# A change to a kernel

A Trainium2 kernel in raw Bass. Each change is traced through the code before it is run; then its result is given, and at the end why.

## The inputs

From the reference program:

~~~python
D_MODEL = 1024
BATCH = 1
SEQ = 512
DEPTH = 2
BLOCK = 128
EPS = 1e-6
HEAD_DIM = 64
SB_HEADS = 8
SW_HEADS = 8
SW_KV_HEADS = 2
SW_GROUP = SW_HEADS // SW_KV_HEADS
WINDOW = 128
SB_WIDTH = SB_HEADS * HEAD_DIM
SW_Q_WIDTH = SW_HEADS * HEAD_DIM
SW_KV_WIDTH = SW_KV_HEADS * HEAD_DIM
EVEN_SPLITS = [SB_WIDTH, SB_WIDTH, SB_WIDTH, SW_Q_WIDTH, SW_KV_WIDTH, SW_KV_WIDTH]
EVEN_IN_WIDTH = sum(EVEN_SPLITS)
EVEN_OUT_WIDTH = SB_WIDTH + SW_Q_WIDTH
REL_BUCKETS = 32
REL_MAX_DIST = 128
MLA_HEADS = 16
MLA_NOPE_DIM = 64
MLA_ROPE_DIM = 32
MLA_V_DIM = 64
MLA_Q_RANK = 384
MLA_KV_RANK = 256
MLA_DOWN_WIDTH = MLA_Q_RANK + MLA_KV_RANK + MLA_ROPE_DIM
ROPE_THETA = 10000.0
FFN_HIDDEN = -(-8 * D_MODEL // (3 * 256)) * 256
N_EVEN = (DEPTH + 1) // 2
N_ODD = DEPTH // 2
F32 = jnp.float32
DEPTH_2 = 1
MIX_DIM = D_MODEL
RWKV_HEADS = 8
RWKV_HEAD_DIM = 64
RWKV_DIM = RWKV_HEADS * RWKV_HEAD_DIM
LORA_W = 64
LORA_A = 64
LORA_G = 128
DIFF_HEADS = 4
DIFF_HEAD_DIM = 64
Q_BLOCK = 128
def setup_inputs(seed=0):
    out = dict(first_inputs(seed))
    for name, value in second_inputs(seed + 1).items():
        if name != "x":
            out[name + "_2"] = value
    return out
def setup_inputs(seed=0):
    import zlib
    import numpy as np
    out = dict(_drawn_inputs(seed))
    spreads = {}
    factors = {'even_sinks': 2.958,
     'mla_q_norm': 8.0,
     'mla_kv_norm': 7.014,
     'k_k_2': 8.0,
     'ln_x_b_2': 5.959,
     'lambda_q1_2': 4.301,
     'lambda_k1_2': 4.157,
     'lambda_q2_2': 5.789,
     'conv_b_2': 3.486}
    for name, (base, spread) in spreads.items():
        noise = np.random.default_rng([zlib.crc32(name.encode()), seed]).standard_normal(out[name].shape)
        drawn = base * np.exp(spread * noise) if base else spread * noise
        out[name] = __import__('jax').numpy.asarray(drawn.astype(out[name].dtype))
    for name, factor in factors.items():
        out[name] = (out[name] * factor).astype(out[name].dtype)
    return out
~~~

## The kernel

This version passes the check below. Parts that the changes do not touch are left out, as marked.

~~~python
from contextlib import ExitStack
import math
import numpy as np
import concourse.bass as bass
from concourse import mybir
F32 = mybir.dt.float32
F32R = mybir.dt.float32r
BF16 = mybir.dt.bfloat16
I32 = mybir.dt.int32
ACT = mybir.ActivationFunctionType
ALU = mybir.AluOpType
AX = mybir.AxisListType
P = 128
SEQ = 512
# ... lines 15 to 27 left out
BL = 32
UW = 2048
CONST_COLS = {}
def constants():
# ... lines 32 to 34 left out
    def put(name, a):
        full = np.zeros((P, a.shape[1]), np.float32)
# ... lines 37 to 137 left out
def build(nc, d, out, scratch, stages):
# ... lines 139 to 155 left out
    with ExitStack() as ctx:
        def sb(name, shape, dt=F32):
            return ctx.enter_context(nc.sbuf_tensor(name, shape, dt))
        def sem(name):
            return ctx.enter_context(nc.semaphore(name))
        banks = ctx.enter_context(nc.psum_tensor("banks", [P, 8 * 512], F32))
        bank = [banks[:, 512 * i:512 * (i + 1)] for i in range(8)]
# ... lines 163 to 171 left out
        with nc.sbuf_tensor("under_split", [P, 2 * KT * SEQ], F32) as under_split:
            pass
        XH = sb("XH", [P, KT, SEQ], F32R)
        XL = sb("XL", [P, KT, SEQ], F32R)
# ... lines 176 to 179 left out
        with nc.sbuf_tensor("under_arena", [P, ARENA], F32R) as under_arena:
# ... lines 181 to 185 left out
        ident = C("ident")
# ... lines 187 to 276 left out
        ot_ready = sem("ot_ready")
        ot_turned = sem("ot_turned")
        ot_hi = sem("ot_hi")
# ... lines 280 to 297 left out
        sub_rstd = sem("sub_rstd")
# ... lines 299 to 320 left out
        inv_out = sem("inv_out")
        inv_in = sem("inv_in")
        inv_solved = sem("inv_solved")
        inv_back = sem("inv_back")
        inv_late = sem("inv_late")
# ... lines 326 to 332 left out
        rw_tok = sem("rw_tok")
# ... lines 334 to 393 left out
        def sb_out(t):
            if t == 3:
                return XH[:, t, :], XL[:, t, :]
# ... lines 397 to 451 left out
        shift = RT[:, 2:5, :]
        raw_a, raw_b = (w_raw[:, (first["mix_out"] + i) % 2, :] for i in range(2))
        Ak = raw_a.rearrange("p (a b) -> p a b", b=CH)
        Asub = raw_b[:, 0:1024].rearrange("p (a b) -> p a b", b=BL)
        XTs = raw_b[:, 1024:2048].rearrange("p (a b) -> p a b", b=BL)
        Xs = Asub
        Xc = XTs
        otok_d = under_split[:, 6144:8192].rearrange("p (a b) -> p a b", b=512)
        outer = NS.rearrange("p a b -> p (a b)")
        taken[0] = base2
        KV = region(512, 2, 4, CH)
        KKtok = region(512, 2, 4, CH)
        Tc = region(3 * 4 * CH, 3, 4 * CH)
        Toff = region(4 * BL, 4, BL)
        taken[0] = base2 + 4096
# ... lines 467 to 469 left out
        XTbd = [x.rearrange("p (a b) -> p a b", b=P) for x in (under_split[:, 4096:6144], late_xt)]
# ... lines 471 to 487 left out
        ssd = small[:, 138:154]
# ... lines 489 to 493 left out
        subg = small[:, 158:159]
# ... lines 495 to 517 left out
        OT_TILES = {"even": 4, "mla": 8, "mix2": 4}
        OT_AT = {"even": 4, "mla": 0, "mix2": 4}
# ... lines 520 to 525 left out
        ATT["diff"] = dict(groups=causal_groups(), heads=8, dv=128,
                           q=lambda h: qd[0:66, h, :], k=lambda h: kd[0:66, h, :],
                           v=lambda h, j: vd[j][:, 128 * (h // 2):128 * (h // 2) + 128], scale=0.125, mask=True)
# ... lines 529 to 532 left out
        for s in stages:
            ot_base[s] = n_ot
            n_ot += {"even": 4, "mla": 8, "mix2": 4}.get(s, 0)
        turn_base = {"mix2": 0}
# ... lines 537 to 565 left out
        def x_ready(name, p):
            return {"even": (turned_out, 1 + p + 1), "ffn0": (lin_free, out_tiles("even") + p + 1),
                    "mla": (down_added, down_base["ffn0"] + p + 1), "ffn1": (lin_free, out_tiles("mla") + p + 1),
                    "pre": (down_added, down_base["ffn1"] + p + 1), "post": (lin_free, out_tiles("mix2") + p + 1),
# ... lines 570 to 619 left out
        def latent_pair(pp):
# ... lines 621 to 623 left out
            return XH[:, slot, :], XL[:, slot, :]
# ... lines 625 to 636 left out
            return x[:, 0:2 * P * tiles].rearrange("p (k s) -> p k s", k=2)
        def chunk(n):
            return slice(n * CH, (n + 1) * CH)
        def base_of(h):
# ... lines 641 to 646 stand in the diff
            return 2 * (t // 2) + r
        def quarter(q):
            return slice(BL * q, BL * (q + 1))
        def pairs(x):
# ... lines 651 to 653 left out
        def two_banks(b, at=0):
            both = banks[:, 512 * b:512 * (b + 2)].rearrange("p (e x) -> p e x", e=2)
# ... lines 656 to 662 left out
        def XT(c):
            return XTbd[c // 4][:, 4 * (c % 4):4 * (c % 4) + 4, :]
# ... lines 665 to 670 left out
        inv = nc.dram_tensor("inverse_blocks", (3, P, BL * BL), F32, kind="Internal").ap()
# ... lines 672 to 689 left out
        def _(sp):
            sp.dma_start(con[:, 0:2 * P], d["const_cols"][:, 0:2 * P]).then_inc(setup_loaded, 16)
            sp.dma_start(vrow[:, :, :], d["vec_rows"].rearrange("(a p) n -> p a n", p=P)).then_inc(setup_loaded, 16)
            def load(slot, src):
                kt, n = src.shape[1], src.shape[2]
                dst = w_raw[:, slot, 0:kt * n].rearrange("p (t n) -> p t n", n=n)
                sp.dma_start(dst, src).then_inc(w_loaded[slot], 16)
            def load_plain(u):
                if u >= 2:
                    sp.wait_ge(w_lo_ready, u - 1)
                load(u % 2, units[u][1])
            def by_block(i):
                return inv[i].rearrange("(n q) (r j) -> q r n j", q=4, j=BL)
            def inverse_blocks():
                sp.wait_ge(rw_ak, 4)
                for q in range(4):
                    sp.dma_start(by_block(0)[q], Ak[quarter(q), :, quarter(q % 2)]).then_inc(inv_out, 16)
                sp.wait_ge(inv_out, 64)
                sp.dma_start(Asub.rearrange("p a b -> p (a b)"), inv[0]).then_inc(inv_in, 16)
# ... lines 709 to 722 stand in the diff
            def load_x(f):
                sp.dma_start(xtok[:, :, P * f:P * (f + 1)],
                             d["x"][0].rearrange("(a p) n -> p a n", p=P)[:, :, P * f:P * (f + 1)])\
                    .then_inc(x_loaded[min(f, KT - 2)], 16)
# ... lines 727 to 730 left out
            sp.dma_start(*half_unit(0)).then_inc(w_first, 16)
            for f in range(1, 4):
                load_x(f)
            sp.dma_start(*half_unit(1)).then_inc(w_loaded[0], 16)
# ... lines 735 to 737 left out
            sp.dma_start(con[:, 2 * P:nconst], d["const_cols"][:, 2 * P:nconst]).then_inc(consts_loaded, 16)
            u = 2
            while u < NU:
                stage = units[u][0]
                if stage.endswith("_up"):
# ... lines 743 to 745 left out
                    with sp.Fori(1, HT // 2) as i:
                        for c, w in enumerate((gate, up)):
                            sp.wait_ge(w_lo_ready, i * 2 + (u + c - 1))
                            load((u + c) % 2, w[:, bass.ds(i * 256, 256)].rearrange("(t p) n -> p t n", p=P))
                    u += HT
                elif stage.startswith("ffn"):
# ... lines 752 to 754 left out
                    with sp.Fori(1, 5) as i:
                        for c in range(2):
                            sp.wait_ge(w_lo_ready, i * 2 + (u + c - 1))
# ... lines 758 to 761 left out
                else:
                    if u == first["mix_out"]:
                        inverse_blocks()
                        sp.wait_ge(rw_al, 2)
                    if u == first["mix_out"] + 1:
                        sp.wait_ge(rw_t, NCH)
                    load_plain(u)
                    u += 1
            for t in range(ST):
                rows = slice(P * t, P * (t + 1))
                for n in range(2):
                    if t == ST - 1 and n == 1:
                        sp.wait_ge(normed_out, KT + 1)
                    else:
                        sp.wait_ge(out_added, 2 * t + n + 1)
                    cols = slice(512 * n, 512 * (n + 1))
                    sp.dma_start(out[0][rows, cols], fin[:, t, cols]).then_inc(stored, 16)
            sp.wait_ge(stored, 16 * 2 * ST)
        @block.gpsimd
        def _(pool):
# ... lines 782 to 798 left out
            pool.dma_start(sinks, d["even_sinks"].broadcast_to([P, 8])).then_inc(side_loaded, 16)
# ... lines 800 to 806 left out
            for n in range(16):
# ... lines 808 to 810 left out
                pool.tensor_tensor(weights, weights, wrinv[:, n % 4, :].unsqueeze(2).broadcast_to([P, 2, 256 - lo]),
                                   ALU.mult).then_inc(wn_w, 1)
            for s in stages:
                if s == "ffn0":
                    pool.wait_ge(sb_olo, 4)
                    pool.dma_start(posb.bitcast(I32), d["positions"].broadcast_to([P, SEQ])).then_inc(pos_loaded, 16)
                if s in ("ffn0", "ffn1"):
                    sum_squares(s)
                    if s == "ffn1":
                        pool.dma_start(lamv[:, 0:256], d["lambdas"].broadcast_to([P, 256])).then_inc(side_loaded, 16)
                if s == "ffn2":
                    sum_squares("post")
                    at = vcol["ln_ffn_post_2"]
                    gains = d["vec_rows"][at:at + KT, :].rearrange("a p -> (a p)").unsqueeze(0)
                    pool.wait_ge(normed_out, KT)
                    pool.dma_start(gain_row, gains.broadcast_to([P, D])).then_inc(side_loaded, 16)
# ... lines 827 to 835 left out
                if s == "mix2":
# ... lines 837 to 858 left out
                    pool.memset(XTbd[0], 0.0).then_inc(rw_zero, 1)
                    pool.wait_ge(inv_in, 16)
# ... lines 861 to 872 left out
                    pool.tensor_copy(Xs, XTs.rearrange("p a b -> p b a")).then_inc(inv_solved, 1)
# ... lines 874 to 910 left out
        def _(act):
# ... lines 912 to 927 left out
            def square(j, src, scale):
                if j >= 3:
                    act.wait_ge(sq_used, summed(j - 2))
                act.activation(squares[:, j % 3, :], src, ACT.Square, scale=scale).then_inc(sq_ready, 1)
# ... lines 932 to 935 left out
            def high(name, p):
                k = tile_at(name, p)
                act.wait_ge(*x_ready(name, p))
                act.activation(XH[:, k, :], X[:, k, :], ACT.Copy, scale=gain_of(name, k)).then_inc(norm_hi, 1)
# ... lines 940 to 947 left out
            def up_split():
# ... lines 949 to 951 left out
                act.activation(w_hi[:, u % 2, :], w_raw[:, u % 2, :], ACT.Copy).then_inc(w_hi_ready, 1)
            def turned_kept(k):
                act.wait_ge(turned, 10 + k + 1)
                act.activation(X[:, k, :], bank[TURN_BANK[k]][:, :], ACT.Copy).then_inc(turned_out, 1)
            def own_split(u):
# ... lines 957 to 959 left out
                act.activation(own_hi, w_raw[:, u % 2, :], ACT.Copy).then_inc(w_hi_ready, 1)
            def reciprocal_root(name, to=rstd, eps=epsb[:, 0:1]):
                act.wait_ge(ss_ready, norm_use[name] + 1)
                link(act.activation(to, bank[7][:, :], ACT.Ln, bias=eps))
                act.activation(to, to, ACT.Exp, scale=-0.5).then_inc(rstd_ready, 1)
            def attention(name, between=lambda n: None):
                A = ATT[name]
                groups, g0, h0 = A["list"], A["g0"], A["h0"]
                def evacuate(n):
# ... lines 969 to 974 left out
                    act.activation(PTb[:, g % 2, lo:hi], bank[3 + g % 2][:, lo:hi], ACT.Copy).then_inc(at_pt, 1)
                for n, (h, gi, tiles) in enumerate(groups):
# ... lines 977 to 983 left out
                    for i, k0, nk, c in tiles:
                        last = act.activation(Pb[:, g % 3, c:c + P * nk], src[:, c:c + P * nk], ACT.Exp,
                                              bias=negm[:, hh % 2, i:i + 1],
                                              scale=A["scale"],
# ... lines 988 to 993 left out
            def latent_attention(half):
                A = ATT[f"mla{half}"]
                groups, g0 = A["list"], A["g0"]
                def evacuate(n):
# ... lines 998 to 1003 left out
                    act.activation(PTm[:, g % 4, lo:hi], bank[3 + g % 2][:, lo:hi], ACT.Copy).then_inc(at_pt, 1)
                def pair_high(p):
                    act.wait_ge(at_o, g0 + 6 * p + 6)
                    pp = 4 * half + p
                    act.activation(latent_pair(pp)[0], bank[5 + pp % 2][:, :], ACT.Copy).then_inc(ot_hi, 1)
# ... lines 1009 to 1026 left out
            def banded_attention():
                def evacuate(n):
# ... lines 1029 to 1032 left out
                    act.activation(PTw[:, n % 4, 0:2 * P * tiles], bank[n % 2][:, 0:2 * P * tiles],
                                   ACT.Copy).then_inc(wn_pt, 1)
# ... lines 1035 to 1053 left out
            def even_out_high(m):
                t, at = EVEN_OUT[m]
                act.wait_ge(wn_o, 8 if m < 2 else 16)
                act.activation(XH[:, 4 + t, :], bank[at][:, :], ACT.Copy).then_inc(ot_hi, 1)
# ... lines 1058 to 1067 left out
            def query_key_high(n):
                act.wait_ge(lin_free, lin_base["even"] + n + 1)
                act.activation(under_arena[:, sb_tile(n)], arena[:, sb_tile(n, True)], ACT.Copy).then_inc(sb_round, 1)
# ... lines 1071 to 1092 left out
            def out_pair(t):
# ... lines 1094 to 1096 left out
                act.activation(sb_out(t)[0], bank[SBOUT][:, :], ACT.Copy).then_inc(sb_ohi, 1)
# ... lines 1098 to 1112 left out
            def even():
                high("even", 0)
                act.wait_ge(w_first, 16)
                act.activation(w_hi[:, 0, 0:1024], w_raw[:, 0, 0:1024], ACT.Copy).then_inc(w_hi_ready, 1)
# ... lines 1117 to 1119 left out
                act.activation(w_hi[:, 0, 1024:2048], w_raw[:, 0, 1024:2048], ACT.Copy).then_inc(w_hi_ready, 1)
# ... lines 1121 to 1126 left out
                for t in range(ST):
                    act.activation(xtok[:, t, :], xtok[:, t, :], ACT.Square,
                                   scale=1.0 / 32, accum_out=xsq[:, t:t + 1]).then_inc(sq_ready, 1)
# ... lines 1130 to 1141 left out
            def ffn_hidden_split(s, u0, j):
                for c in range(2):
                    k = 2 * j + c
                    to = XH[:, k % 4, :] if j else early_hi[:, c, :]
                    act.activation(to, hid[:, k, :], ACT.Copy).then_inc(hs_hi, 1)
            def ffn(s):
# ... lines 1148 to 1150 left out
                def up_high(i, last=False):
# ... lines 1152 to 1156 left out
                    act.activation(w_hi[:, (u0 + 1) % 2, :], w_raw[:, (u0 + 1) % 2, :], ACT.Copy).then_inc(w_hi_ready, 1)
                def body(i):
# ... lines 1159 to 1170 left out
                    else:
                        act.wait_ge(w_loaded[u0 % 2], i * 16 + 16 * (u0 // 2 + 2))
                        act.wait_ge(g_ready, i * 2 + (h0 + 2))
                        act.activation(w_hi[:, u0 % 2, :], w_raw[:, u0 % 2, :], ACT.Copy).then_inc(w_hi_ready, 1)
# ... lines 1175 to 1203 left out
                with act.Fori(0, 4) as i:
                    for c in range(2):
# ... lines 1206 to 1208 left out
                        act.activation(w_hi[:, slot, :], w_raw[:, slot, :], ACT.Copy).then_inc(w_hi_ready, 1)
                        for e in range(2):
                            act.activation(XH[:, 2 * c + e:2 * c + e + 1, :],
                                           hid[:, bass.ds(i * 4 + (4 + 2 * c + e), 1), :], ACT.Copy).then_inc(hs_hi, 1)
# ... lines 1213 to 1222 left out
                if s == "ffn2":
                    for t in range(ST):
                        for n in range(2):
                            i = 2 * t + n
                            act.wait_ge(down_ready, down_base["ffn2"] + i + 1)
                            act.activation(junk[i], bank[i][:, :], ACT.Square, scale=1.0 / 32,
# ... lines 1229 to 1231 left out
                        act.activation(frstd[:, t:t + 1], frstd[:, t:t + 1], ACT.Exp, scale=-0.5).then_inc(rstd_ready, 1)
            def mla():
# ... lines 1234 to 1246 left out
                for k in range(3):
                    act.wait_ge(xh_free, xh_freed["mla"] + k + 1)
                    act.activation(XH[:, k, :], cq[:, k, :], ACT.Copy, scale=gain_of("q", k)).then_inc(norm_hi, 1)
                reciprocal_root("q", to=rstd1)
                L += 6
                for half in range(2):
                    for u in tok_units(f"mla_q{half}"):
                        split(u + 1)
                        for t in range(4):
                            h = 4 * (u - first[f"mla_q{half}"]) + t
                            act.wait_ge(lin_ready, L + h + 1)
                            act.activation(qc[0:64, h, :], bank[(L + h) % 4][0:64, :], ACT.Copy).then_inc(lin_act, 1)
# ... lines 1259 to 1261 left out
                        if half == 0 and u == first["mla_q0"]:
                            for i in range(2):
                                act.wait_ge(kv_normed, i + 1)
                                act.wait_ge(xh_free, xh_freed["mla"] + 3 + i + 1)
                                act.activation(XH[:, 3 + i, :], cq[:, 3 + i, :], ACT.Copy).then_inc(norm_hi, 1)
                    L += 8
                    for u in tok_units(f"mla_kv{half}"):
                        split(u + 1)
                        for t in range(4):
                            act.wait_ge(lin_ready, L + t + 1)
                            act.activation(kc[0:64, 2 * t, :], bank[(L + t) % 4][0:64, :], ACT.Copy).then_inc(lin_act, 1)
                    if half == 0:
                        act.wait_ge(krope_ready, 1)
                        act.activation(kc[64:128, :, :], krope[64:128, :].unsqueeze(1).broadcast_to([64, 8, SEQ]),
                                       ACT.Copy).then_inc(krope_spread, 1)
# ... lines 1277 to 1279 left out
            def mix2():
                act.wait_ge(gains_ready, 1)
                feed("pre")
                L = lin_base["mix2"]
# ... lines 1284 to 1291 left out
                act.activation(rstd1, rstd1, ACT.Exp, scale=-0.5).then_inc(first_rstd, 1)
                reciprocal_root("pre", eps=eps2)
                for u in rw:
                    if u > rw[1]:
                        split(u + 1)
                    for t in range(2):
                        j = 2 * (u - rw[0]) + t
                        act.wait_ge(lin_free, L + j + 1)
                        act.activation(rwkv_tile(j), shift[:, j % 3, :], ACT.Identity,
                                       scale=mu1[:, j:j + 1]).then_inc(lin_act, 1)
# ... lines 1302 to 1313 left out
                for t in range(4):
                    if t >= 1:
                        act.wait_ge(rw_keys, t)
                    act.activation(RT[:, 1, :], kk[:, t, :], ACT.Square, scale=V("k_k_2", t)).then_inc(rw_sqs, 1)
                    if t >= 1:
                        act.wait_ge(rw_rk, t)
                    act.activation(RT[:, 3, :], aa[:, t, :], ACT.Identity, scale=V("k_a_2", t),
# ... lines 1321 to 1324 left out
                    act.activation(RT[:, 2, :], RT[:, 4, :], ACT.Exp, scale=DS)
                    act.activation(RT[:, 4, :], RT[:, 4, :], ACT.Exp, scale=-DS)
                    act.activation(RT[:, 0, :], RT[:, 0, :], ACT.Exp, scale=-DS).then_inc(rw_exp, 1)
# ... lines 1328 to 1330 left out
                    link(act.activation(RT[:, 1, :], RT[:, 1, :], ACT.Ln, scale=2.0 ** 30))
                    act.activation(RT[:, 1, :], RT[:, 1, :], ACT.Exp, scale=-0.5, bias=epsb[:, 2:3]).then_inc(rw_rn, 1)
                act.wait_ge(rw_facl, 1)
                act.activation(fac[:, :, 0:NCH - 1], facl[:, :, 0:NCH - 1], ACT.Exp, scale=-DS)
                act.wait_ge(rw_rk, 4)
                attention("diff")
                def off_diagonal(c):
# ... lines 1338 to 1340 left out
                    for h in range(2):
                        r = quarter(2 * h + 1)
                        m = act.activation(Toff[r, :, :], pairs(off_block(c)[r, :]), ACT.Copy, scale=-1.0)
                    m.then_inc(rw_tl, 1)
                def values_by_token(c):
                    act.wait_ge(rw_turn, 2 * c + 1)
                    if c >= 2:
                        act.wait_ge(rw_y, c - 1)
                    act.activation(VAtok[:, c % 2, :, :, :].rearrange("p a t d -> p (a t d)"), bank[6][:, :],
                                   ACT.Copy).then_inc(rw_tok, 1)
                def keys_by_token(c):
                    act.wait_ge(rw_turn, 2 * c + 2)
# ... lines 1353 to 1375 stand in the diff
                    act.activation(U, compact(1, 4 * CH), ACT.Copy).then_inc(rw_uc, 1)
                    if c == NCH - 1:
                        split(first["mix_out"])
                    if c + 1 < NCH:
                        off_diagonal(c + 1)
                        keys_by_token(c + 1)
                        values_by_token(c + 1)
# ... lines 1383 to 1386 left out
                def group_rstd(t):
# ... lines 1388 to 1390 left out
                    link(act.activation(XiT[:, t % 2, :], bank[VAR[t % 2]][:, :], ACT.Ln, scale=1.0 / 64,
                                        bias=epsb[:, 3:4]))
                    act.activation(XiT[:, t % 2, :], XiT[:, t % 2, :], ACT.Exp, scale=-0.5).then_inc(gn_rstd, 1)
                def group_high(t):
                    act.wait_ge(gn_out, t + 1)
                    act.activation(XH[:, t, :], Xi[:, t % 2, :], ACT.Copy).then_inc(gn_hi, 1)
# ... lines 1397 to 1416 left out
            for s in stages:
                {"even": even, "mla": mla, "mix2": mix2}.get(s, lambda: ffn(s))()
        @block.vector
        def _(dve):
# ... lines 1421 to 1432 left out
            def low(name, p):
                k = tile_at(name, p)
                dve.wait_ge(norm_hi, split_base[name] + p + 1)
                dve.scalar_tensor_tensor(XL[:, k, :], X[:, k, :], gain_of(name, k), XH[:, k, :].bitcast(F32),
                                         ALU.mult, ALU.subtract).then_inc(norm_lo, 1)
            def columns(n):
                dve.wait_ge(rcol_turned, n)
                link(dve.tensor_copy(rcol.unsqueeze(2), bank[5][:, :].rearrange("p (a b) -> p a b", b=P)[:, :, 0:1]))
            def attention(name, between=lambda n: None):
                A = ATT[name]
                groups, g0, h0 = A["list"], A["g0"], A["h0"]
                last_gi = len(A["groups"]) - 1
                def maxima(n):
# ... lines 1446 to 1456 left out
                    dve.tensor_scalar(negm[:, hh % 2, i0:i1 + 1], rowmax[:, hh % 2, i0:i1 + 1], -A["scale"], None,
                                      ALU.mult).then_inc(at_m, 1)
                def head_end(h):
# ... lines 1460 to 1462 left out
                    if h == 7:
                        dve.wait_ge(at_on, hh)
                    link(dve.reciprocal(rinv, rsum[:, hh % 2, :]))
                    if h % 2:
                        link(dve.tensor_scalar(rinv, rinv, lam[:, 2:3], None, ALU.mult))
                    o = bank[5 + hh % 2][:, 0:4 * dv].rearrange("p (i v) -> p i v", v=dv)
                    r = rinv.unsqueeze(2).broadcast_to([P, 4, dv])
                    dst = otok_d[:, :, 128 * (h // 2):128 * (h // 2) + 128]
                    if h % 2:
                        dst = odt
                    dve.tensor_tensor(dst, o, r, ALU.mult).then_inc(at_on, 1)
                def difference(h):
                    full = otok_d[:, :, 128 * (h // 2):128 * (h // 2) + 128]
                    dve.wait_ge(at_on, h0 + h + 1)
                    link(dve.tensor_tensor(full, full, odt, ALU.subtract))
                def squared(h):
                    full = otok_d[:, :, 128 * (h // 2):128 * (h // 2) + 128]
                    link(dve.tensor_tensor(odt, full, full, ALU.mult))
                def square_sum(h):
                    last = dve.tensor_reduce(ssd[:, 4 * (h // 2):4 * (h // 2) + 4], odt, AX.X, ALU.add)
                    if h == 7:
                        last.then_inc(sub_sum, 1)
                    else:
                        link(last)
# ... lines 1487 to 1498 left out
            def banded_attention():
                def maxima(n):
# ... lines 1501 to 1505 left out
                    if i < 2:
                        dve.tensor_copy(Sw[:, n % 2, :, 256:257], two_heads(nsinks, pair).unsqueeze(2))
# ... lines 1508 to 1526 left out
            def even_out_low(m):
                t, at = EVEN_OUT[m]
                dve.wait_ge(ot_hi, ot_base["even"] + m + 1)
                dve.tensor_tensor(XL[:, 4 + t, :], bank[at][:, :], XH[:, 4 + t, :].bitcast(F32),
# ... lines 1531 to 1574 left out
            def even():
# ... lines 1576 to 1590 left out
                for u in tok_units("even_qkv"):
                    split(u + 1)
                    j = u - first["even_qkv"]
                    if j == 0:
                        for t in range(ST):
                            dve.wait_ge(sq_ready, t + 1)
                            dve.tensor_scalar(sq_acc[:, P * t:P * (t + 1)], ident, xsq[:, t:t + 1], None, ALU.mult)\
# ... lines 1598 to 1697 left out
            def ffn(s):
# ... lines 1699 to 1711 left out
                def body(i):
# ... lines 1713 to 1736 left out
                    for c in range(2):
# ... lines 1738 to 1744 left out
                        dve.tensor_tensor(hid[:, bass.ds(i * 2 + c, 1), :], sg[:, c, :].unsqueeze(1),
                                          other.unsqueeze(1), ALU.mult).then_inc(hid_done, 1)
# ... lines 1747 to 1764 left out
                with dve.Fori(0, 4) as i:
                    for c in range(2):
# ... lines 1767 to 1770 left out
                        for e in range(2):
                            j = 2 * c + e
                            dve.wait_ge(hs_hi, i * 4 + (hs0 + j + 1))
                            dve.tensor_tensor(XL[:, j:j + 1, :], hid[:, bass.ds(i * 4 + (4 + j), 1), :],
                                              XH[:, j:j + 1, :].bitcast(F32), ALU.subtract).then_inc(hs_lo, 1)
# ... lines 1776 to 1865 left out
            def latent_attention(half):
                A = ATT[f"mla{half}"]
# ... lines 1868 to 1888 left out
                def pair_low(p):
                    pp = 4 * half + p
                    hi, lo = latent_pair(pp)
                    dve.wait_ge(ot_hi, ot_base["mla"] + pp + 1)
# ... lines 1893 to 1969 left out
            def mix2():
# ... lines 1971 to 2019 left out
                strict = C("strict").unsqueeze(1).broadcast_to([P, NCH, CH])
# ... lines 2021 to 2082 left out
            def decays(t):
# ... lines 2084 to 2089 left out
                link(dve.tensor_copy(cmid[:, t, :].unsqueeze(2), cs[:, :, CH // 2 - 1:CH // 2]))
                link(dve.tensor_tensor(cs, cs, cmid[:, t, :].unsqueeze(2).broadcast_to([P, NCH, CH]), ALU.subtract))
                dve.tensor_copy(cend[:, t, :].unsqueeze(2), cs[:, :, CH - 1:CH])
# ... lines 2093 to 2106 left out
            def rwkv_chunks():
                incl, strict = (C(n).unsqueeze(1).broadcast_to([P, 4, CH]) for n in ("incl", "strict"))
# ... lines 2109 to 2119 left out
                def inverse(c):
                    dve.wait_ge(rw_xx, c + 1)
                    for h in range(2):
                        m = dve.tensor_copy(XT(c)[quarter(2 * h), :, quarter(2 * h + 1)],
# ... lines 2124 to 2154 stand in the diff
                        if c == 0:
                            dve.tensor_tensor(by_pair(new), two_banks(2), by_pair(rate), ALU.mult).then_inc(rw_st, 1)
                        else:
                            link(dve.tensor_tensor(by_pair(new), by_pair(S[:, c % 2, :, :]), two_banks(2), ALU.add))
# ... lines 2159 to 2164 stand in the diff
                def finish(t):
                    y = vv[:, t, :]
                    dve.wait_ge(gn_rstd, t + 1)
                    if t >= 2:
# ... lines 2169 to 2173 left out
                def low(t):
                    dve.wait_ge(gn_hi, t + 1)
                    dve.tensor_tensor(XL[:, t, :], Xi[:, t % 2, :], XH[:, t, :].bitcast(F32), ALU.subtract)\
# ... lines 2177 to 2190 left out
            dve.tensor_copy(identR[:, :], ident).then_inc(setup_ready, 1)
# ... lines 2192 to 2194 left out
            for s in stages:
                {"even": even, "mla": mla, "mix2": mix2}.get(s, lambda: ffn(s))()
        @block.tensor
        def _(pe):
# ... lines 2199 to 2203 left out
            def columns(name, src=rstd):
                pe.wait_ge(rstd_ready, norm_use[name] + 1)
                for s in range(ST):
                    m = pe.transpose(bank[5][:, P * s:P * (s + 1)], src[:, P * s:P * (s + 1)], ident)
                m.then_inc(rcol_turned, 1)
            def feature_tile(u, kt, n, cols, M, x0, L, first_k=True, last_k=True, release=False, to=None):
                hi, lo = wv(u, n, kt)
                to = L % 4 if to is None else to
                for k in range(kt):
                    for j, (w, x) in enumerate(((hi, XH), (hi, XL), (lo, XH))):
# ... lines 2214 to 2218 left out
            def feature_pair(u, n, cols, L, name):
                hi, lo = wv(u, n, KT)
                for p in range(KT):
                    k = tile_at(name, p)
                    pe.wait_ge(norm_lo, split_base[name] + p + 1)
                    for t in range(2):
                        for j, (w, x) in enumerate(((hi, XH), (hi, XL), (lo, XH))):
# ... lines 2226 to 2229 left out
            def token_tile(u, kt, n, cols, N, x0, s, L, to=None):
                hi, lo = wv(u, n, kt)
                to = L % 4 if to is None else to
                for k in range(kt):
                    for j, (w, x) in enumerate(((hi, XH), (hi, XL), (lo, XH))):
# ... lines 2235 to 2237 left out
            def late_unit(u, cols, L):
                hi, lo = wv(u, 256, KT)
                for k in range(KT):
                    for j, x in enumerate((XH, XL)):
                        pe.matmul(bank[L % 4][:, :], cols(hi, k), x[:, k, :], start=(k == 0 and j == 0), stop=False)
                unit(u)
                for k in range(KT):
                    m = pe.matmul(bank[L % 4][:, :], cols(lo, k), XH[:, k, :], start=False, stop=(k == KT - 1))
# ... lines 2246 to 2263 left out
            def attention(name, between=lambda n: None):
                A = ATT[name]
# ... lines 2266 to 2279 left out
                def turn(n):
# ... lines 2281 to 2285 left out
                    for i, k0, nk, c in tiles:
                        for j in range(nk):
                            s = slice(c + P * j, c + P * (j + 1))
                            m = pe.transpose(bank[3 + g % 2][:, s], Pb[:, g % 3, s], ident)
# ... lines 2290 to 2317 left out
            def latent_attention(half, L):
                A = ATT[f"mla{half}"]
# ... lines 2320 to 2823 left out
            def mix2():
# ... lines 2825 to 2913 left out
            def fill(n, b=1):
                for _ in range(n):
                    pe.matmul(bank[b][:, :], ident, con[:, 0:512], start=True, stop=True)
            def rwkv_chunks():
# ... lines 2918 to 2929 left out
                def turn_values():
                    for i in range(2):
                        pe.transpose(bank[6][:, part(i, P)], Tc[:, 1, part(i, P)], ident)
                    for i in range(2):
                        m = pe.transpose(bank[6][:, part(2 + i, P)], Tc[:, 2, part(i, P)], ident)
                    m.then_inc(rw_turn, 1)
                def turn_keys(c):
                    at = 4 * CH if c else 0
                    for i in range(2):
                        m = pe.transpose(bank[0 if c else 3][:, at + P * i:at + P * (i + 1)],
                                         Tc[:, 0, part(i, P)], ident)
# ... lines 2941 to 2987 left out
                    return m
                def off_diagonal(c):
                    pe.wait_ge(rw_al, min(c, 1) + 1)
                    if c == 0:
# ... lines 2992 to 2997 stand in the diff
                                          Xc[quarter(2 * h), 4 * c + t, :], start=True, stop=True)
# ... lines 2999 to 3006 stand in the diff
                            m = pe.matmul(inverse_block(c)[quarter(2 * h), part(t, BL)], Toff[r, t, :], XT(c)[r, t, r],
                                          start=True, stop=True)
                    m.then_inc(rw_xx, 1)
# ... lines 3010 to 3016 stand in the diff
                pe.wait_ge(rw_rk, 4)
                pe.wait_ge(rw_keys, 4)
                for t in range(4):
                    key_key(0, t, 0)
# ... lines 3021 to 3026 left out
                m.then_inc(rw_a2, 1)
                key_rate(0, 1).then_inc(rw_a2, 1)
                pe.wait_ge(rw_vbd, 1)
# ... lines 3030 to 3046 stand in the diff
                    last = c == NCH - 1
                    if c >= 1:
                        pe.wait_ge(rw_st, c)
# ... lines 3050 to 3065 left out
                                    out_state(c - 1, t + 1, 1)
                    pe.wait_ge(rw_xt, c + 1)
                    if not last:
# ... lines 3069 to 3083 stand in the diff
                        pe.wait_ge(rw_yc, c)
                    out_values(c, 0)
                    out_values(c, 2)
                    pe.wait_ge(rw_uc, c + 1)
# ... lines 3088 to 3103 left out
                    else:
                        pe.wait_ge(rw_am, 2 * c + 3)
                        pe.wait_ge(rw_tok, 2 * c + 4)
# ... lines 3107 to 3122 left out
            def group_norm(L, last_values):
# ... lines 3124 to 3136 left out
                def rows(k, start=False, stop=False):
                    for t in range(2):
                        for j, (w, x) in enumerate(((hi, XH), (hi, XL), (lo, XH))):
# ... lines 3140 to 3165 left out
            for j in range(3):
                m = pe.transpose(bank[0][:, P * j:P * (j + 1)], vrow[:, j, :], ident)
            m.then_inc(turned, 1)
            for s in stages:
                {"even": even, "mla": mla, "mix2": mix2}.get(s, lambda: ffn(s))()
# ... lines 3171 to 3194 left out
~~~

## The check

Each version is built for the chip and then run in the instruction-level simulator with its race detector on. The run must end, and the outputs must be finite and agree with the reference within bounds. A version can fail by a data race, a semaphore race, a deadlock, NaN or inf, wrong values, a read of memory that it has not written, or a refusal by the build. The simulator fills memory that was never written with NaN and refuses most reads of bytes that still belong to an earlier tile.

## Change 1, to the kernel above

~~~diff
--- before.py
+++ after.py
@@ -641,6 +641,9 @@
             return 64 * (h % 2)
         def side(h):
             return slice(CH * h, CH * (h + 1))
+        diff_turned = banks[:, 1024:2048].rearrange("p (e x) -> p e x", e=2)[:, :, 256:512]
+        def diff_part(x, t):
+            return x[:, 4 + t, :].rearrange("p (e x) -> p e x", e=2)
         def token_side(t):
             return side(t % 2)
         def token_slot(t, r):
@@ -709,14 +712,21 @@
                 sp.wait_ge(inv_solved, 1)
                 sp.dma_start(inv[1], XTs.rearrange("p a b -> p (a b)")).then_inc(inv_in, 16)
                 sp.wait_ge(inv_solved, 2)
-                sp.dma_start(inv[2], Xs.rearrange("p a b -> p (a b)")).then_inc(inv_out, 16)
+                solved = Xs.rearrange("p a b -> p (a b)")
+                sp.dma_start(inv[2][0:32], solved[0:32]).then_inc(inv_out, 16)
                 sp.wait_ge(inv_in, 32)
                 sp.wait_ge(rw_zero, 1)
                 for q in range(4):
-                    sp.dma_start(XTbd[0][quarter(q), :, quarter(q)], by_block(1)[q][:, 0:16, :]).then_inc(inv_back, 16)
+                    sp.dma_start(XTbd[0][quarter(q), 0:8, quarter(q)], by_block(1)[q][:, 0:8, :]).then_inc(inv_back, 16)
+                sp.dma_start(inv[2][32:P], solved[32:P]).then_inc(inv_in, 16)
                 sp.wait_ge(inv_out, 80)
                 for q in range(4):
-                    sp.dma_start(Xc[quarter(q), :, :], by_block(2)[q]).then_inc(inv_back, 16)
+                    sp.dma_start(Xc[quarter(q), 0:8, :], by_block(2)[q][:, 0:8, :]).then_inc(inv_back, 16)
+                sp.wait_ge(inv_in, 48)
+                for q in range(4):
+                    sp.dma_start(Xc[quarter(q), 8:32, :], by_block(2)[q][:, 8:32, :]).then_inc(inv_late, 16)
+                for q in range(4):
+                    sp.dma_start(XTbd[0][quarter(q), 8:16, quarter(q)], by_block(1)[q][:, 8:16, :]).then_inc(inv_late, 16)
                 sp.wait_ge(rw_zero, 2)
                 for q in range(4):
                     sp.dma_start(XTbd[1][quarter(q), :, quarter(q)], by_block(1)[q][:, 16:32, :]).then_inc(inv_late, 16)
@@ -1353,23 +1363,20 @@
                     act.activation(KKtok[:, c % 2, :, :], turned_keys(c), ACT.Copy).then_inc(rw_tok, 1)
                 def diff_out(t):
                     act.wait_ge(ot_turned, turn_base["mix2"] + t + 1)
-                    act.activation(XH[:, 4 + t, :], bank[t][:, :], ACT.Copy, scale=subg).then_inc(ot_hi, 1)
+                    act.activation(diff_part(XH, t), diff_turned, ACT.Copy, scale=subg).then_inc(ot_hi, 1)
+                keys_by_token(0)
+                values_by_token(0)
                 act.wait_ge(sub_sum, 1)
                 link(act.activation(ssd, ssd, ACT.Ln, scale=1.0 / 128, bias=epsb[:, 1:2]))
                 act.activation(ssd, ssd, ACT.Exp, scale=-0.5).then_inc(sub_rstd, 1)
-                keys_by_token(0)
-                values_by_token(0)
-                diff_out(0)
-                diff_out(1)
                 off_diagonal(0)
                 for c in range(NCH):
                     act.wait_ge(rw_p, 2 * c + 1)
                     if c >= 1:
                         act.wait_ge(rw_u, c)
                     act.activation(by_pair(Pn), two_banks(0), ACT.Copy, scale=-1.0).then_inc(rw_pc, 1)
-                    if c == 0:
-                        diff_out(2)
-                        diff_out(3)
+                    if 1 <= c <= 4:
+                        diff_out(c - 1)
                     act.wait_ge(rw_u, c + 1)
                     if c >= 1:
                         act.wait_ge(rw_y, c)
@@ -2124,31 +2131,30 @@
                                             pairs(inverse_block(c)[quarter(2 * h), :]))
                     m.then_inc(rw_xt, 1)
                 def diff_low(t):
-                    dve.wait_ge(ot_turned, turn_base["mix2"] + 4)
+                    dve.wait_ge(ot_turned, turn_base["mix2"] + t + 1)
                     dve.wait_ge(ot_hi, ot_base["mix2"] + t + 1)
-                    dve.scalar_tensor_tensor(XL[:, 4 + t, :], bank[t][:, :], subg, XH[:, 4 + t, :].bitcast(F32),
+                    dve.scalar_tensor_tensor(diff_part(XL, t), diff_turned, subg, diff_part(XH, t).bitcast(F32),
                                              ALU.mult, ALU.subtract).then_inc(ot_lo, 1)
                 def added(c):
                     dve.wait_ge(rw_y, c + 1)
                     y = vv[:, :, chunk(c)]
                     dve.tensor_tensor(y, y, compact(7), ALU.add).then_inc(rw_yc, 1)
+                def diff_scaled(h):
+                    o = otok_d[:, :, 128 * h:128 * h + 128]
+                    if h == 0:
+                        dve.wait_ge(sub_rstd, 1)
+                    dve.tensor_tensor(o, o, ssd[:, 4 * h:4 * h + 4].unsqueeze(2).broadcast_to([P, 4, P]),
+                                      ALU.mult).then_inc(ot_ready, 1)
                 by_keys(0)
                 by_rates(0)
-                dve.wait_ge(sub_rstd, 1)
-                for h in range(4):
-                    o = otok_d[:, :, 128 * h:128 * h + 128]
-                    dve.tensor_tensor(o, o, ssd[:, 4 * h:4 * h + 4].unsqueeze(2).broadcast_to([P, 4, P]),
-                                      ALU.mult).then_inc(ot_ready, 1)
-                diff_low(0)
-                diff_low(1)
                 inverse(0)
-                diff_low(2)
-                diff_low(3)
                 for c in range(NCH):
                     if c >= 1:
                         added(c - 1)
                     if c + 1 < NCH:
                         by_keys(c + 1)
+                        if 1 <= c <= 4:
+                            diff_low(c - 1)
                         new = S[:, (c + 1) % 2, :, :]
                         rate = fac[:, :, c:c + 1].broadcast_to([P, 4, CH])
                         dve.wait_ge(rw_s, c + 1)
@@ -2159,6 +2165,8 @@
                             dve.tensor_tensor(new, new, rate, ALU.mult).then_inc(rw_st, 1)
                         inverse(c + 1)
                         by_rates(c + 1)
+                        if c < 4:
+                            diff_scaled(c)
                 added(NCH - 1)
                 split(first["mix_out"])
             def group_norm():
@@ -2992,6 +3000,8 @@
                         pe.wait_ge(inv_back, 128)
                     else:
                         pe.wait_ge(rw_xt, c)
+                    if c == 2:
+                        pe.wait_ge(inv_late, 192)
                     for t in range(4):
                         for h in range(2):
                             m = pe.matmul(off_block(c)[quarter(2 * h + 1), part(t, BL)], Aq[quarter(2 * h), 4 * c + t, :],
@@ -2999,8 +3009,6 @@
                     m.then_inc(rw_t, 1)
                 def inverse(c):
                     pe.wait_ge(rw_tl, c + 1)
-                    if c == 4:
-                        pe.wait_ge(inv_late, 64)
                     for t in range(4):
                         for h in range(2):
                             r = quarter(2 * h + 1)
@@ -3010,7 +3018,8 @@
                 def diff_out(t):
                     pe.wait_ge(ot_ready, t + 1)
                     for i in range(ST):
-                        m = pe.transpose(bank[t][:, P * i:P * (i + 1)], otok_d[:, i, P * t:P * (t + 1)], ident)
+                        m = pe.transpose(diff_turned[:, i // 2, P * (i % 2):P * (i % 2 + 1)],
+                                         otok_d[:, i, P * t:P * (t + 1)], ident)
                     m.then_inc(ot_turned, 1)
                 def diff_kept(t):
                     pe.wait_ge(ot_lo, ot_base["mix2"] + t + 1)
@@ -3030,17 +3039,12 @@
                 pe.wait_ge(at_on, ATT["diff"]["h0"] + 8)
                 turn_values()
                 turn_keys(0)
-                fill(2)
-                for t in range(4):
-                    if t == 3:
-                        pe.wait_ge(rw_tok, 1)
-                    diff_out(t)
+                fill(1)
                 pe.wait_ge(rw_am, 1)
                 for t in range(4):
                     key_key(1, t, 1)
                 off_diagonal(0)
                 pe.wait_ge(rw_tok, 2)
-                diff_kept(1)
                 from_values(0).then_inc(rw_p, 1)
                 inverse(0)
                 for c in range(NCH):
@@ -3069,15 +3073,15 @@
                         pe.wait_ge(rw_vbd, c + 2)
                         pe.wait_ge(rw_tok, 2 * c + 2)
                         turn_values()
-                    if c == 0:
-                        fill(1, 7)
+                    if 1 <= c <= 4:
+                        diff_out(c - 1)
                     pe.wait_ge(rw_pc, c + 1)
                     state_solved(c)
                     if not last:
                         turn_keys(c + 1)
                         off_diagonal(c + 1)
-                    if c == 0:
-                        diff_kept(3)
+                    if 1 <= c <= 4:
+                        diff_kept(c - 1)
                     if not last:
                         state_values(c)
                     if c >= 1:
~~~

### Trace

1. Hunks in order.
   - Helpers: `diff_turned` is columns 1024:2048 of `banks` as two halves of 512, columns 256:512 of each, so the upper halves of banks 2 and 3. `diff_part(x, t)` is tile 4+t as [P, 2, 256].
   - SP: the `inv[2]` store is split at row 32. The loads into `XTbd[0]` and `Xc` are split at block 8. Semaphores are `inv_in`, `inv_out`, `inv_back`, `inv_late`.
   - ACT: `diff_out` reads `diff_turned`. The token copies precede the `sub_sum` wait. `diff_out(c - 1)` runs in trips 1 to 4.
   - DVE: `diff_low` waits for `ot_turned` t+1 instead of 4. `diff_scaled(h)` runs at the end of trips 0 to 3, `diff_low(c - 1)` inside trips 1 to 4.
   - PE: `inv_late` 192 is awaited in `off_diagonal(2)`. `diff_out` and `diff_kept` move into trips 1 to 4, with one `fill` fewer before the loop and the `fill(1, 7)` of trip 0 gone.

2. Do the split stores cover what the split loads read? `by_block` is `"(n q) (r j) -> q r n j"` with q=4, so a DRAM row is 4n+q. Rows 0:32 are blocks n = 0..7, and rows 32:128 are n = 8..31. `Xc[..., 0:8, :]` loads after `inv_out` 80 (four stores make 64, plus 16). `Xc[..., 8:32, :]` loads after `inv_in` 48 (load 16, `inv[1]` 32, second part 48). Each total needs every increment issued so far, so partial DMA completions cannot satisfy it. The page on DMA in the Trainium skill warns that two in-flight DMAs on one semaphore can satisfy an intermediate count. Here the third `inv_in` DMA is issued only after `sp.wait_ge(inv_in, 32)`, which closes it.

3. Do PE reads of late blocks wait? `off_diagonal(c)` reads block 4c+t, so c=0 and 1 use 0..7, which `inv_back` 128 (eight loads) covers. At c=2 the index is 8 and the wait is `inv_late` 192: four `Xc`, four `XTbd[0]` and four `XTbd[1]` loads, 12 × 16 = 192. `XT(2)` starts at `XTbd[0]` block 8 and is read by `inverse` after `off_diagonal(2)` on PE. The `XTbd[1]` loads need `rw_zero` 2, whose producer is left out; the printed lines show no cycle through it.

4. Are the PSUM halves safe? In trip c, PE first meets `pe.wait_ge(rw_st, c)`, which follows the DVE read of `two_banks(2)` for trip c-1. Then `diff_out(c - 1)` writes the upper halves of banks 2 and 3. ACT reads after `ot_turned` c, and DVE after both `ot_turned` c and `ot_hi`, so the two readers are ordered. PE runs `diff_kept(c - 1)`, a wait for `ot_lo`, before `state_values(c)`. Trip 1: `ot_turned` 1, then `ot_hi`, then `ot_lo`, then `state_values(1)`. The banks of `state_solved` and `off_diagonal` are left out; no printed line puts them in banks 2 and 3. Columns: i=0..3 go to [i//2, 128·(i%2)], so 512 token columns in order, matching `diff_part`.

5. Does the loop order deadlock? PE trip 1 `diff_out(0)` needs `ot_ready` 1, raised by `diff_scaled(0)` at the end of DVE trip 0. That needs `sub_rstd`, raised by ACT before its loop, after `keys_by_token(0)` and `values_by_token(0)`, whose `rw_turn` increments PE issues before its loop. ACT trip 1 raises `rw_pc` before waiting on `ot_turned`, and PE transposes before waiting on `rw_pc`. DVE `by_keys(c + 1)` precedes `diff_low(c - 1)`; the PE line feeding it is left out. No printed cycle.

6. Why did the earlier `diff_low` wait for all four turns? The question is what bytes `XL[:, 4 + t, :]` shares. `under_split` is `2 * KT * SEQ` = 8192 words (KT = 1024/128 = 8, SEQ = 512). It is released with `pass`, and `XH` and `XL` are then taken at the same place, 4096 words each. So `XH` is words 0..4095 and `XL` is 4096..8191. `otok_d` is `under_split[:, 6144:8192]` as [P, 4, 512]. `XL[:, 4 + t, :]` starts at 4096 + 512·(4+t) = 6144 + 512t, which is `otok_d[:, t, :]` exactly: token tile t, columns of all four heads.

7. Run by hand. DVE trip 0: `diff_scaled(0)` scales `otok_d[:, :, 0:128]`, `ot_ready` 1. PE trip 1: `diff_out(0)` transposes `otok_d[:, i, 0:128]` for i=0..3, `ot_turned` 1. DVE trip 1: `diff_low(0)` now waits only for `ot_turned` 1, then writes `XL[:, 4, :]`, all 512 columns of `otok_d[:, 0, :]`. Heads 1, 2 and 3 of tokens 0..127 have been neither scaled nor turned, and they are replaced by low parts.

8. Later in trip 1, `diff_scaled(1)` multiplies `otok_d[:, :, 128:256]`. For token tile 0 it reads words 6272..6399, now low parts of head 0, and writes them back scaled, so it damages `XL[:, 4, :]` too. PE trip 2 `diff_out(1)` transposes that block as head 1. Trip 2: `diff_low(1)` writes `otok_d[:, 1, :]`, destroying heads 2 and 3 of tokens 128..255. Trip 3: `diff_low(2)` destroys head 3 of tokens 256..383. Trip 4: `diff_low(3)` comes after the last turn and harms nothing more.

9. Does this show as a race first? `diff_low(0)` against `diff_scaled(1)`: between them DVE waits `rw_s` 2, and PE reaches `state_values(1)` only after `diff_kept(0)` has seen `ot_lo`; the line raising `rw_s` is left out, but it belongs to the state bank DVE then reads. `diff_scaled(1)` against `diff_out(1)` is ordered by `ot_ready` 2. `diff_low(1)` against `diff_out(1)` is ordered by `ot_turned` 2. The accesses are ordered, in the wrong order. All bytes were written and are finite.

10. Forecast: the DMA split and bank sharing hold on the printed lines. The weakened wait lets `diff_low` overwrite unread heads on every schedule. Six of sixteen (token tile, head) blocks of the differential attention then hold tiny residuals instead of their outputs, far beyond rounding. The run should end with finite, wrong values. A reported race on the shared bytes is the lesser possibility.

Verdict before the run: it gives wrong values (chance of passing: 4 in 100).

### Result

The version read memory that it had not written, or went out of bounds.

~~~text
RuntimeError: Attempt to read data for sbuf tensor under_split (id: 14) accessed memory that's potentially conflicting with
  - XL (line 158, 
~~~

## Trying a fix

Steps 6 to 8 found it: `diff_low(0)` puts `XL`, allocated at line 158, over heads of `under_split` still unread. Pairing source block (token i, head h) with (h, i) makes each group of turned blocks exactly the bytes its low parts need.

~~~diff
--- before.py
+++ after.py
@@ -643,6 +643,7 @@
             return slice(CH * h, CH * (h + 1))
         diff_turned = banks[:, 1024:2048].rearrange("p (e x) -> p e x", e=2)[:, :, 256:512]
-        def diff_part(x, t):
-            return x[:, 4 + t, :].rearrange("p (e x) -> p e x", e=2)
+        def diff_blocks(t):
+            return [(diff_turned[:, h // 2, P * (h % 2):P * (h % 2 + 1)], h,
+                     slice(P * (h ^ t), P * ((h ^ t) + 1))) for h in range(4)]
         def token_side(t):
             return side(t % 2)
@@ -1364,5 +1365,7 @@
                 def diff_out(t):
                     act.wait_ge(ot_turned, turn_base["mix2"] + t + 1)
-                    act.activation(diff_part(XH, t), diff_turned, ACT.Copy, scale=subg).then_inc(ot_hi, 1)
+                    for src, h, s in diff_blocks(t):
+                        m = act.activation(XH[:, 4 + h, s], src, ACT.Copy, scale=subg)
+                    m.then_inc(ot_hi, 1)
                 keys_by_token(0)
                 values_by_token(0)
@@ -2134,6 +2137,8 @@
                     dve.wait_ge(ot_turned, turn_base["mix2"] + t + 1)
                     dve.wait_ge(ot_hi, ot_base["mix2"] + t + 1)
-                    dve.scalar_tensor_tensor(diff_part(XL, t), diff_turned, subg, diff_part(XH, t).bitcast(F32),
-                                             ALU.mult, ALU.subtract).then_inc(ot_lo, 1)
+                    for src, h, s in diff_blocks(t):
+                        m = dve.scalar_tensor_tensor(XL[:, 4 + h, s], src, subg, XH[:, 4 + h, s].bitcast(F32),
+                                                     ALU.mult, ALU.subtract)
+                    m.then_inc(ot_lo, 1)
                 def added(c):
                     dve.wait_ge(rw_y, c + 1)
@@ -2166,6 +2171,7 @@
                         inverse(c + 1)
                         by_rates(c + 1)
-                        if c < 4:
-                            diff_scaled(c)
+                        if c == 0:
+                            for h in range(4):
+                                diff_scaled(h)
                 added(NCH - 1)
                 split(first["mix_out"])
@@ -3017,8 +3023,7 @@
                     m.then_inc(rw_xx, 1)
                 def diff_out(t):
-                    pe.wait_ge(ot_ready, t + 1)
-                    for i in range(ST):
-                        m = pe.transpose(diff_turned[:, i // 2, P * (i % 2):P * (i % 2 + 1)],
-                                         otok_d[:, i, P * t:P * (t + 1)], ident)
+                    pe.wait_ge(ot_ready, 4)
+                    for dst, h, s in diff_blocks(t):
+                        m = pe.transpose(dst, otok_d[:, h ^ t, P * h:P * (h + 1)], ident)
                     m.then_inc(ot_turned, 1)
                 def diff_kept(t):
~~~

Each trip turns four blocks with token tile h ^ t, a set closed under swapping head and token, so its low parts overwrite only turned bytes. All scaling precedes the first low part. Semaphore totals stay the same, and the last `diff_kept` covers all tiles. The risks are a check that tracks coarser ranges than blocks, and a second fault in the left-out lines, such as the producer of `rw_zero` 2. Chance of passing: 68 in 100.

The patched version passed the check.

The run confirms that pairing the blocks, with all the scaling before the first low part, closes the refused read and that no second fault showed. It does not test the five hunks apart, and the patched version was not run on a chip. The patch cures the fault: each low part lands on bytes already turned. It gives up the scaling spread over trips 0 to 3, all of which now ends trip 0. The turns in trips 1 to 4, the shared banks and the split stores stay.

## Why change 1 failed

The deciding rule comes from the check and the message: most reads through one tensor of bytes last written through another are refused, finite or not. Before the change, `dve.wait_ge(ot_turned, turn_base["mix2"] + 4)` let no low part be written until every head had been turned.

A chip would be harmed too (not run). `diff_low(0)` and `diff_scaled(1)` stand on VectorE's queue in that order, so heads 1 to 3 of tile 0 would be lost.

The trace in hindsight. Steps 6 to 8 found the cause, and their overlap and six lost blocks of sixteen recount correctly.

Steps 9 and 10 missed the class. Step 9 weighed a race, and closed with "All bytes were written and are finite.", which is true but does not make the read go through. The check's text says that the simulator refuses most reads of bytes that "still belong to an earlier tile", and the message applies this to bytes of `under_split` that `XL` had overwritten. The two names were already in hand: `XL` writes the bytes, and `otok_d`, a view of `under_split`, reads them. Step 10 then weighed wrong values against a race and never named a refused read; its "The run should end with finite, wrong values." is false for this simulator, and so is the verdict.

The patched version keeps the shorter wait in `diff_low` and passes, so the wait alone was not at fault: it was too short for the order in which the blocks were scaled and turned.

To carry over. When a change weakens a wait that stands before a write to a tensor aliasing another, or moves the other tensor's reads, map the written words onto the old tensor's layout and list its reads still to come. If one remains, expect this simulator, which refuses most such reads, to refuse that read before any value is compared, or else wrong values.
